# A change to a kernel

A Trainium2 kernel in raw Bass. Each change is traced through the code before it is run; then its result is given, and at the end why.

## The inputs

From the reference program:

~~~python
D_MODEL = 1024
BATCH = 1
SEQ = 256
DEPTH = 1
D_MIX = D_MODEL
ATTN_WIDTH = D_MIX // 2
HGRN_WIDTH = D_MIX - ATTN_WIDTH
ATTN_HEAD_DIM = 64
N_Q_HEADS = ATTN_WIDTH // ATTN_HEAD_DIM
N_KV_HEADS = 2
KV_WIDTH = N_KV_HEADS * ATTN_HEAD_DIM
WINDOW = 128
ATTN_BLOCK = 128
HGRN_HEAD_DIM = 128
N_HGRN_HEADS = HGRN_WIDTH // HGRN_HEAD_DIM
HGRN_CHUNK = 64
N_EXPERTS = 32
TOP_K = 4
D_EXPERT = D_MODEL
SWIGLU_LIMIT = 7.0
SWIGLU_ALPHA = 1.702
LN_EPS = 1e-5
RMS_EPS = 1e-6
DEEPNORM_ALPHA = (2.0 * DEPTH) ** 0.25
DEEPNORM_BETA = (8.0 * DEPTH) ** -0.25
IN_WIDTHS = (ATTN_WIDTH, KV_WIDTH, KV_WIDTH, HGRN_WIDTH, HGRN_WIDTH, HGRN_WIDTH, HGRN_WIDTH, HGRN_WIDTH)
IN_COLS = sum(IN_WIDTHS)
IN_SPLITS = tuple(int(c) for c in np.cumsum(IN_WIDTHS)[:-1])
kernel_name = 'hymba_swa_hgrn2_moe_encoder'
_drawn_inputs = setup_inputs
def setup_inputs(seed: int = 0) -> dict:
    key = jax.random.key(seed)
    ks = jax.random.split(key, 20)
    f32 = jnp.float32
    nrm = lambda k, shape, sc: jax.random.normal(k, shape, f32) * sc
    col_scale = jnp.concatenate([
        jnp.full((w,), sc, f32) for w, sc in zip(
            IN_WIDTHS, (1.0, 1.0, DEEPNORM_BETA, 1.0, DEEPNORM_BETA, 1.0, 1.0, 1.0))])
    return {
        'x': nrm(ks[0], (BATCH, SEQ, D_MODEL), 1.0),
        'emb_ln_g': 1.0 + nrm(ks[1], (D_MODEL,), 0.02),
        'emb_ln_b': nrm(ks[2], (D_MODEL,), 0.02),
        'w_in': nrm(ks[3], (DEPTH, D_MODEL, IN_COLS), D_MODEL ** -0.5) * col_scale,
        'attn_sink': nrm(ks[4], (DEPTH, N_Q_HEADS), 0.5),
        'hgrn_lb_logits': nrm(ks[5], (2, DEPTH + 1, HGRN_WIDTH), 0.1),
        'hgrn_norm_g': 1.0 + nrm(ks[6], (DEPTH, HGRN_WIDTH), 0.02),
        'w_out': nrm(ks[7], (DEPTH, D_MIX, D_MODEL), D_MIX ** -0.5 * DEEPNORM_BETA),
        'ln1_g': 1.0 + nrm(ks[8], (DEPTH, D_MODEL), 0.02),
        'ln1_b': nrm(ks[9], (DEPTH, D_MODEL), 0.02),
        'w_router': nrm(ks[10], (DEPTH, D_MODEL, N_EXPERTS), D_MODEL ** -0.5),
        'b_router': nrm(ks[11], (DEPTH, N_EXPERTS), 0.01),
        'w_up': nrm(ks[12], (DEPTH, N_EXPERTS, D_MODEL, 2 * D_EXPERT), D_MODEL ** -0.5),
        'b_up': nrm(ks[13], (DEPTH, N_EXPERTS, 2 * D_EXPERT), 0.01),
        'w_down': nrm(ks[14], (DEPTH, N_EXPERTS, D_EXPERT, D_MODEL), D_EXPERT ** -0.5 * DEEPNORM_BETA),
        'b_down': nrm(ks[15], (DEPTH, N_EXPERTS, D_MODEL), 0.01),
        'ln2_g': 1.0 + nrm(ks[16], (DEPTH, D_MODEL), 0.02),
        'ln2_b': nrm(ks[17], (DEPTH, D_MODEL), 0.02),
    }
def setup_inputs(seed=0):
    import zlib
    import numpy as np
    out = dict(_drawn_inputs(seed))
    spreads = {}
    factors = {'attn_sink': 4.59,
     'hgrn_norm_g': 4.64,
     'b_router': 2.935,
     'b_up': 8.0,
     'b_down': 8.0,
     'ln2_g': 2.864,
     'ln2_b': 2.874}
    for name, (base, spread) in spreads.items():
        noise = np.random.default_rng([zlib.crc32(name.encode()), seed]).standard_normal(out[name].shape)
        drawn = base * np.exp(spread * noise) if base else spread * noise
        out[name] = __import__('jax').numpy.asarray(drawn.astype(out[name].dtype))
    for name, factor in factors.items():
        out[name] = (out[name] * factor).astype(out[name].dtype)
    return out
~~~

## The kernel

This version passes the check below. Parts that the changes do not touch are left out, as marked.

~~~python
from contextlib import ExitStack
import concourse.bass as bass
from concourse import mybir
F32 = mybir.dt.float32
F32R = mybir.dt.float32r
BF16 = mybir.dt.bfloat16
I32 = mybir.dt.int32
U32 = mybir.dt.uint32
ALU = mybir.AluOpType
ACT = mybir.ActivationFunctionType
AX_X = mybir.AxisListType.X
P = 128
TOPK = 4
# ... lines 14 to 17 left out
DEEP_ALPHA = 2.0 ** 0.25
FAR = 1e30
NOT_HERE = 4096.0
SLOTS = 64
def counted(eng, sem):
    state = {"n": 0}
    def tick(ins):
        state["n"] += 1
        ins.then_inc(sem, 1)
    def settle():
        eng.wait_ge(sem, state["n"])
    def link(ins):
        tick(ins)
        settle()
    return link, tick, settle, state
def encoder_layer(nc, x, emb_ln_g, emb_ln_b, w_in, attn_sink, hgrn_lb_logits, hgrn_norm_g, w_out,
                  ln1_g, ln1_b, w_router, b_router, w_up, b_up, w_down, b_down, ln2_g, ln2_b, out):
    D = x.shape[2]
    KT = D // P
    TT = x.shape[1] // P
    TOK = TT * P
    NE = w_router.shape[2]
# ... lines 40 to 59 left out
    with ExitStack() as ctx:
        def sb(name, shape, dt=F32):
            return ctx.enter_context(nc.sbuf_tensor(name, shape, dt))
        def sem(name):
            return ctx.enter_context(nc.semaphore(name))
        bank = [ctx.enter_context(nc.psum_tensor(f"bank{i}", [P, 512], F32)) for i in range(8)]
# ... lines 66 to 71 left out
        hT = sb("hT", [P, KT, TOK])
# ... lines 73 to 95 left out
        X = sb("X", [P, TT, D])
        route = hT[:, :, :].rearrange("p k n -> p (k n)")
        hot = route[:, 0:2 * TT * TOPK * NE].rearrange("p (m t j e) -> p m t j e", m=2, t=TT, j=TOPK)
        pick = route[:, 512:512 + TT * SLOTS].rearrange("p (t n) -> p t n", t=TT)
# ... lines 100 to 113 left out
        lnp = lncat[:, 0:2 * D].rearrange("p (i n) -> p i n", i=2)
# ... lines 115 to 127 left out
        ident = sb("ident", [P, P])
        ident_a = sb("ident_a", [P, P])
        ones = sb("ones", [P, P])
        below = sb("below", [P, P])
        maskF = sb("maskF", [P, P])
        maskB = sb("maskB", [P, P])
        dist = sb("dist", [P, TT, TOK])
        iota_s = sb("iota_s", [P, 2, SLOTS])
        part = sb("part", [P, 1])
        epsc = sb("epsc", [P, 2])
        warm = sb("warm", [P, 1])
        normg = sb("normg", [P, HW])
# ... lines 140 to 147 stand in the diff
        lbs = sb("lbs", [P, 2, NH])
        lbe = sb("lbe", [P, 2, 2, NH])
        st = sb("st", [P, TT, 2, 6])
        mv = sb("mv", [P, TT, 2])
        rstd = sb("rstd", [P, TT])
# ... lines 153 to 157 left out
        lg = sb("lg", [P, TT, NE])
        m8 = sb("m8", [P, TT, 8])
        i8 = sb("i8", [P, TT, 8], U32)
        i8f = sb("i8f", [P, TT, 8])
        nm0 = sb("nm0", [P, TT])
        g4 = sb("g4", [P, TT, TOPK])
        gs = sb("gs", [P, TT])
        mask = sb("mask", [P, TT, NE])
        gate = sb("gate", [P, TT, NE])
        key = sb("key", [P, TT, NE])
        cnt = sb("cnt", [NE, 8])
        esel = sb("esel", [P, NPASS])
# ... lines 170 to 182 stand in the diff
                 "y_normed stored dve_step act_step pool_step tail_step").split()
        s = {n: sem(n) for n in names}
        win_in = [sem(f"win_in{i}") for i in range(WBUF)]
        proj_read = [sem(f"proj_read{i}") for i in range(len(GROUPS))]
        job_read = [sem(f"job_read{i}") for i in range(4)]
        chunk_in = [sem(f"chunk_in{i}") for i in range(BUFS)]
        BATCH = [(t, g) for t in range(TT) for g in range(NG)]
        def two(kind, b):
            return [(kind, b, 0), (kind, b, 1)]
        def two_of(name):
            return [("proj", name, 0), ("proj", name, 1)]
        STEPS = [("hT", 0, 0), ("hT", 0, 1), ("first", 0, 0), ("hT", 1, 0), ("hT", 1, 1), ("first", 0, 1), ("first", 1, 0)]
        STEPS += [("first", 1, 1), ("proj", "qa", 1), ("proj", "kv", 0)] + two_of("zf0") + two("score", 0) + two("score", 1)
        STEPS += two_of("zf1") + two("pT", 0) + two("score", 2)
        STEPS += two_of("qh") + two("pT", 1) + two("score", 3)
# ... lines 198 to 207 stand in the diff
            eng.wait_ge(s["job_done"], J[j] + 1)
        def job_is_read(eng, j):
            eng.wait_ge(job_read[J[j] % 4], J[j] // 4 + 1)
        def job_bank(j):
            return bank[J[j] % 4]
        def read(ins, j):
            ins.then_inc(job_read[J[j] % 4], 1)
        def proj_bank(name, i):
            return bank[4 + 2 * (GI[name] % 2) + i]
        def kpt(d):
            return hg[d]["Dl"].rearrange("p (t n) -> p t n", t=TT)
        def a_of(d):
            return hg[d]["A"][:, 0:TT * NH * HG_CHUNK].rearrange("p (t h n) -> p t h n", t=TT, h=NH)
        def unit_is_done(eng, name, half=1):
            eng.wait_ge(s["proj_done"], UI[name, half if (name, 1) in UI else 0] + 1)
# ... lines 223 to 282 left out
        def _(sp):
            for t in range(TT):
                sp.dma_start(X[:, t, :], x_v[:, t, :]).then_inc(s[f"x_in{t}"], 16)
            for u, (name, h) in enumerate(UNITS):
# ... lines 287 to 291 left out
                if u == 2:
                    for i, v in enumerate((emb_ln_g, emb_ln_b)):
                        sp.dma_start(lnp[:, i, :], v.partition_broadcast(P)).then_inc(s["emb_in"], 16)
# ... lines 295 to 311 left out
            sp.dma_start(lnp[:, 0, :], ln1_g[0].partition_broadcast(P)).then_inc(s["ln1_in"], 16)
            sp.dma_start(lnp[:, 1, :], ln1_b[0].partition_broadcast(P)).then_inc(s["ln1_in"], 16)
# ... lines 314 to 316 left out
            sp.wait_ge(s["job_done"], J["o", 1, 0] + 1)
# ... lines 318 to 323 left out
            for c in range(2):
                sp.dma_start(ysb[c * SLOTS:c * SLOTS + NE, :], b_down[0][:, c * 512:(c + 1) * 512]).then_inc(s["bias_in"], 16)
            sp.wait_ge(s["mix_done"], 2 * TT)
            load_chunk(sp, 7)
            sp.wait_ge(s["job_done"], J["catT", 3, 0] + 1)
            sp.wait_ge(s["x1_ready"], 2 * TT)
# ... lines 330 to 356 left out
            for t in range(TT):
                for n in range(2):
                    w = slice(n * D // 2, (n + 1) * D // 2)
                    sp.wait_ge(s["y_normed"], 2 * t + n + 1)
                    sp.dma_start(out_v[:, t, w], X[:, t, w]).then_inc(s["stored"], 16)
            sp.wait_ge(s["stored"], 16 * 2 * TT)
        @block.gpsimd
        def _(pool):
# ... lines 365 to 390 left out
            const(g.iota(iota_s[:, :, :], pattern=[[0, 2], [1, SLOTS]], base=0, channel_multiplier=0,
# ... lines 392 to 401 left out
        @block.scalar
        def _(act):
            a = nc.scalar
            link, tick, settle, _ = counted(act, s["act_step"])
# ... lines 406 to 411 stand in the diff
            def preload(f):
                link(a.activation(warm[:, :], epsc[:, 0:1], f))
            def turned(kind, t, i):
                job_is_done(act, (kind, t, i))
                read(a.copy(hT[:, 4 * i:4 * i + 4, t * P:(t + 1) * P],
                            job_bank((kind, t, i))[:, :].rearrange("p (k n) -> p k n", k=4)), (kind, t, i))
# ... lines 418 to 420 left out
            act.wait_ge(s["hT_params"], 1)
            for t in range(TT):
                if t == 1:
                    ln_std(0, 1)
                job_is_done(act, ("hT", t, 0))
                for k in range(4):
                    ins = a.activation(hT[:, k, t * P:(t + 1) * P], job_bank(("hT", t, 0))[:, k * P:(k + 1) * P],
# ... lines 428 to 433 left out
            def high(u):
# ... lines 435 to 437 left out
                a.copy(w_high(u), w_raw(u)).then_inc(s["w_high_ready"], 1)
            high(1)
            for i in range(2):
                for t in range(TT):
                    job_is_read(act, ("hT", t, i))
                a.copy(h_high[:, 4 * i:4 * i + 4, :], hT[:, 4 * i:4 * i + 4, :]).then_inc(s["h_high_ready"], 1)
# ... lines 444 to 448 left out
            act.dma_start(wr[:, :, :], w_router[0].rearrange("(k p) n -> p k n", p=P)).then_inc(s["par_in"], 16)
            act.dma_start(br[:, :], b_router[0].partition_broadcast(P)).then_inc(s["par_in"], 16)
# ... lines 451 to 529 left out
            for t in range(TT):
                job_is_done(act, ("o", t, 0))
                for h in range(NH):
                    w = slice(h * P, (h + 1) * P)
                    ins = a.activation(scanm[:, t * HW + h * P:t * HW + (h + 1) * P], job_bank(("o", t, 0))[:, w], ACT.Square,
                                       accum_out=ssq[:, t, h:h + 1])
                    tick(ins)
                settle()
                a.activation(rr[:, t, :], ssq[:, t, :], ACT.Sqrt, bias=epsc[:, 1:2], scale=1.0 / P).then_inc(s["rms_std"], 1)
                if t == 0:
                    job_is_done(act, ("catT", 2, 0))
                    read(a.copy(hT[:, 4:8, 0:P], job_bank(("catT", 2, 0))[:, :].rearrange("p (k n) -> p k n", k=4)),
                         ("catT", 2, 0))
# ... lines 543 to 550 stand in the diff
                a.activation(g4[:, t, :], m8[:, t, 0:TOPK], ACT.Exp, bias=nm0[:, t:t + 1],
                             accum_out=gs[:, t:t + 1]).then_inc(s["g4_ready"], 1)
            def tokens_out(p):
                act.wait_ge(s["gath_done"], p + 1)
                a.copy(xg, bank[0][:, :]).then_inc(s["xg_ready"], 1)
# ... lines 556 to 559 left out
            def activated(p):
                for n in range(2):
                    act.wait_ge(s["glu_ready"], 2 * p + n + 1)
                    w = slice(n * 256, n * 256 + 256)
                    a.activation(sig[:, w], glu[:, w], ACT.Sigmoid, scale=SIG_ALPHA).then_inc(s["sig_ready"], 1)
            def summed(used, b=2):
                act.wait_ge(s["chunk_used"], used)
                a.copy(ysb, bank[b][:, :]).then_inc(s["y_ready"], 1)
# ... lines 568 to 585 left out
            act.sem_inc(s["put_ready"], 1)
            act.sem_inc(s["y_ready"], 1)
# ... lines 588 to 604 left out
        def _(dve):
            v = nc.vector
            link, tick, settle, vstate = counted(dve, s["dve_step"])
            def norm_stats(src, t):
                for h in range(2):
                    tick(v.bn_stats(st[:, t, h, :], src[:, t, h * 512:(h + 1) * 512]))
                settle()
                v.bn_aggr(mv[:, t, :], st[:, t, :, :]).then_inc(s["var_ready"], 1)
            def turned(kind, t, i):
                job_is_done(dve, (kind, t, i))
                read(v.tensor_copy(hT[:, 4 * i:4 * i + 4, t * P:(t + 1) * P],
                                   job_bank((kind, t, i))[:, :].rearrange("p (k n) -> p k n", k=4)), (kind, t, i))
            def centred(t):
                dve.wait_ge(s["std_ready"], t + 1)
                link(v.reciprocal(rstd[:, t:t + 1], rstd[:, t:t + 1]))
                v.tensor_scalar(X[:, t, :], X[:, t, :], mv[:, t, 0:1], rstd[:, t:t + 1], ALU.subtract,
                                ALU.mult).then_inc(s["h_ready"], 1)
            def scaled_out(t):
                job_is_done(dve, ("hT", t, 1))
                for k in range(4):
                    ins = v.tensor_scalar(hT[:, 4 + k, t * P:(t + 1) * P], job_bank(("hT", t, 1))[:, k * P:(k + 1) * P],
                                          embT[:, 0, 4 + k:5 + k], embT[:, 1, 4 + k:5 + k], ALU.mult, ALU.add)
                    if k < 3:
                        tick(ins)
                    if k == 2:
                        settle()
                read(ins, ("hT", t, 1))
            dve.wait_ge(s["x_in0"], 16)
            norm_stats(X, 0)
            centred(0)
            dve.wait_ge(s["lb_ps"], 1)
            v.tensor_copy(embT[:, :, :], bank[7][:, 16:32].rearrange("p (m k) -> p m k", m=2)).then_inc(s["hT_params"], 1)
            dve.wait_ge(s["x_in1"], 16)
            norm_stats(X, 1)
            dve.wait_ge(s["hT_params"], 1)
# ... lines 640 to 645 stand in the diff
                dve.wait_ge(s["w_high_ready"], u - SPLIT[0] + 1)
                v.tensor_tensor(w_low(u), w_raw(u), w_high(u).bitcast(F32), ALU.subtract).then_inc(s["w_low_ready"], 1)
            low(1)
            for i in range(2):
                dve.wait_ge(s["h_high_ready"], i + 1)
                for t in range(TT):
                    job_is_read(dve, ("hT", t, i))
                k4 = slice(4 * i, 4 * i + 4)
                v.tensor_tensor(h_low[:, k4, :], hT[:, k4, :], h_high[:, k4, :].bitcast(F32),
                                ALU.subtract).then_inc(s["h_low_ready"], 1)
            low(2)
            def embedded(t):
                link(v.tensor_tensor(X[:, t, :], X[:, t, :], lnp[:, 0, :], ALU.mult))
                link(v.tensor_tensor(X[:, t, :], X[:, t, :], lnp[:, 1, :], ALU.add))
            link(v.tensor_tensor(lbs[:, :, :], lbt[:, :, 0, :], lbt[:, :, 1, :], ALU.max))
            v.tensor_tensor(lbe[:, :, :, :], lbt[:, :, :, :],
                            lbs[:, :, :].unsqueeze(2).broadcast_to([P, 2, 2, NH]), ALU.subtract).then_inc(s["lbm_ready"], 1)
# ... lines 663 to 681 left out
                    tick(v.tensor_copy(kpad[o * DH:(o + 1) * DH, g, o, :], proj_bank("kv", 0)[g * DH:(g + 1) * DH, 0:TOK]))
            tick(v.tensor_copy(va[:, :, :], proj_bank("kv", 1)[:, 0:TOK].rearrange("p (t n) -> p t n", t=TT)))
            settle()
            dve.sem_inc(proj_read[GI["kv"]], 1)
            low(5)
            low(6)
            def bias_rest(r, n):
                dve.wait_ge(s["bup_split"], 2 * n - 1)
                v.tensor_tensor(braw[r, :], braw[r, :], bsplit16[r, :], ALU.subtract).then_inc(s["bias_left"], 1)
            def cseq(ap):
                return ap.rearrange("p (c n) -> p c n", n=HG_CHUNK)
            def gates(d):
# ... lines 694 to 699 left out
                v.tensor_scalar(B["k"], B["qe"], -1.0, 1.0, ALU.mult, ALU.add).then_inc(s["logf_ready"], 1)
            def rescaled(d):
# ... lines 702 to 708 left out
                v.tensor_tensor(cseq(B["A"]), C3, C3[:, :, ref:ref + 1].broadcast_to(shape),
                                ALU.subtract).then_inc(s["exps_in"], 1)
                v.tensor_tensor(cseq(B["Dl"]), C3[:, :, last:last + 1].broadcast_to(shape), C3,
                                ALU.subtract).then_inc(s["exps_in"], 1)
            def q_in():
# ... lines 714 to 717 left out
                dve.sem_inc(proj_read[GI["qh"]], 1)
            def scaled(d):
# ... lines 720 to 723 left out
                v.tensor_tensor(B["kp"], B["kp"], B["k"], ALU.mult).then_inc(s["kpT_ready"], 1)
                v.tensor_tensor(B["qrel"], B["qrel"], qhT, ALU.mult).then_inc(s["aT_ready"], 1)
                v.tensor_tensor(B["krel"], B["krel"], B["k"], ALU.mult).then_inc(s["aT_ready"], 1)
                tick(v.memset(a_of(d), 0.0))
                settle()
                v.tensor_tensor(B["qe"], B["qe"], qhT, ALU.mult).then_inc(s["S_ready"], 1)
            def scores(b):
# ... lines 731 to 752 left out
                v.tensor_scalar(nm[:, b % 2, :], mx[:, :], -1.0, None, ALU.mult).then_inc(s["mx_ready"], 1)
            def shared(b):
# ... lines 755 to 758 left out
                v.tensor_tensor(sc, sc, rden[:, b % 2, :].unsqueeze(2).broadcast_to([P, QPG, TOK]),
                                ALU.mult).then_inc(s["prob_shared"], 1)
# ... lines 761 to 797 left out
            unit_is_done(dve, "ih")
            tick(v.tensor_copy(ih[:, 0, :], proj_bank("ih", 0)[:, :]))
            v.tensor_copy(ih[:, 1, :], proj_bank("ih", 1)[:, :]).then_inc(proj_read[GI["ih"]], 1)
            shared(3)
            bias_rest(slice(0, 3 * NE), 1)
# ... lines 803 to 808 stand in the diff
            for t in range(TT):
                dve.wait_ge(s["zg_sig"], t + 1)
                link(v.tensor_tensor(gz[:, t, :], gz[:, t, :], proj_bank("zg", t)[:, :], ALU.mult))
                link(v.tensor_tensor(gz[:, t, :], gz[:, t, :], normg[:, :], ALU.mult))
            dve.sem_inc(proj_read[GI["zg"]], 1)
# ... lines 814 to 819 stand in the diff
                for h in range(NH):
                    tick(v.scalar_tensor_tensor(
                        out=rec[:, t, h * P:(h + 1) * P],
                        in0=job_bank(("o", t, 0))[:, h * P:(h + 1) * P],
                        scalar=rr[:, t, h:h + 1], in1=gz[:, t, h * P:(h + 1) * P], op0=ALU.mult, op1=ALU.mult))
                settle()
                dve.sem_inc(s["rec_cat"], 1)
                dve.sem_inc(job_read[J["o", t, 0] % 4], 1)
# ... lines 828 to 880 stand in the diff
            for t in range(TT):
                tick(v.tensor_tensor(hot[:, 1, t, :, :], hot[:, 0, t, :, :],
                                     g4[:, t, :].unsqueeze(2).broadcast_to([P, TOPK, NE]), ALU.mult))
            settle()
            v.tensor_reduce(gate[:, :, :], hot[:, 1, :, :, :].rearrange("p t j e -> p t e j"), AX_X,
                            ALU.add).then_inc(s["gate_ready"], 1)
            link(v.tensor_copy(cnt[:, 0:1], bank[7][0:NE, 0:1]))
            for i in range(1, TOK // SLOTS):
                tick(v.tensor_scalar(cnt[:, i:i + 1], cnt[:, 0:1], float(SLOTS * i + 1), None, ALU.is_ge))
            settle()
            v.tensor_reduce(cnt[:, 4:5], cnt[:, 1:4], AX_X, ALU.add).then_inc(s["ex_ready"], 1)
            dve.wait_ge(s["route_done"], 1)
            tick(v.tensor_copy(keyT, bank[5][0:NE, 0:TOK]))
            for c in range(2):
                tick(v.tensor_copy(putT[c * SLOTS:c * SLOTS + NE, :], bank[5][0:NE, TOK:2 * TOK]))
            link(v.tensor_scalar(cnt[:, 5:6], bank[7][0:NE, 1:2], float(NE), None, ALU.add))
# ... lines 897 to 906 left out
            dve.sem_inc(s["sel_ready"], 1)
# ... lines 908 to 910 left out
            v.tensor_scalar(plan[0:1, NPASS:NPASS + 1], bank[4][0:1, NPASS:NPASS + 1], float(NE), None,
                            ALU.add).then_inc(s["plan_ready"], 1)
            v.tensor_scalar(plan[0:1, NPASS + 1:NPASS + 2], bank[4][0:1, NPASS:NPASS + 1], float(NE - 1), None,
                            ALU.add).then_inc(s["plan_ready"], 1)
# ... lines 915 to 917 left out
            dve.sem_inc(s["plan_read"], 1)
            done = vstate["n"]
            def expert_pass(p, here, following, first=False, last=False):
                dve.wait_ge(s["put_ps"], p + 1)
                for t in range(TT):
                    v.tensor_scalar(gpick[:, t, :], iota_s[:, :, :].rearrange("p a n -> p (a n)"),
                                    keyp[:, t, here], gatep[:, t, here],
                                    ALU.is_equal, ALU.mult).then_inc(s["picked"], 1)
                dve.wait_ge(s["gath_done"], p + 1)
                dve.wait_ge(s["chunk_used"], used(up_at(0, 0)) if first else p * CHUNKS + used(up_at(1, 0)) - CHUNKS)
                for t in range(0 if last else TT):
                    v.tensor_scalar(pick[:, t, :], iota_s[:, 0, :], keyp[:, t, following], None,
                                    ALU.is_equal).then_inc(s["picked"], 1)
                if not last:
                    v.tensor_copy(bsel[:, :], esel[:, following].broadcast_to([P, SLOTS])).then_inc(s["picked"], 1)
                for n in range(2):
                    dve.wait_ge(s["chunk_used"], used(up_at(0, UPC - 1)) if first else p * CHUNKS + used(up_at(1, UPC - 1)) - CHUNKS)
# ... lines 935 to 938 left out
                for n in range(2):
# ... lines 940 to 942 left out
                    v.scalar_tensor_tensor(out=lin[:, w], in0=lin[:, w], scalar=1.0, in1=glu[:, w],
                                           op0=ALU.add, op1=ALU.mult).then_inc(s["dve_step"], 1)
                    dve.wait_ge(s["dve_step"], done + 2 * p + n + 1)
                    dve.wait_ge(s["sig_ready"], 2 * p + n + 1)
                    v.tensor_tensor(act_[:, w], lin[:, w], sig[:, w], ALU.mult).then_inc(s["act_ready"], 1)
# ... lines 948 to 955 left out
            for t in range(TT):
# ... lines 957 to 960 left out
                v.bn_aggr(mv[:, t, :], st[:, t, :, :]).then_inc(s["var_ready"], 1)
            for t in range(TT):
                dve.wait_ge(s["var_ready"], 2 * TT + t + 1)
# ... lines 964 to 967 left out
                dve.wait_ge(s["std_ready"], 2 * TT + t + 1)
                t3(v.reciprocal(rstd[:, t:t + 1], rstd[:, t:t + 1]))
                s3()
                for n in range(2):
                    w = slice(n * 512, n * 512 + 512)
                    v.scalar_tensor_tensor(out=X[:, t, w], in0=X[:, t, w], scalar=rstd[:, t:t + 1],
                                           in1=ln2p[:, 1, w], op0=ALU.mult, op1=ALU.add).then_inc(s["y_normed"], 1)
        @block.tensor
        def _(pe):
            mm = nc.tensor.matmul
            tr = nc.tensor.transpose
            pe.wait_ge(s["consts"], IDENT_CONSTS)
            def turn(b, src, tiles):
                for n, (t, k) in enumerate(tiles):
                    ins = tr(b[:, n * P:(n + 1) * P], src[:, t, k * P:(k + 1) * P], ident[:, :])
                return ins
# ... lines 984 to 990 stand in the diff
                    pe.wait_ge(s["lbm_ready"], 1)
                if half == 0 and g >= 2:
                    pe.wait_ge(proj_read[g - 2], 1)
                w = w_raw(u).rearrange("p (k n) -> p k n", k=KT)
                pe.wait_ge(win_in[u % WBUF], 16 * (u // WBUF + 1))
                def products(outs, columns=True):
                    for k in range(KT):
                        for out, wc, hc in outs:
                            ops = (w[:, k, wc], hT[:, k, hc])
                            ins = mm(out, *(ops if columns else ops[::-1]), start=(k == 0), stop=(k == KT - 1))
                    return ins
                def rounded(outs, columns=True):
                    high, low = (x.rearrange("p (k n) -> p k n", k=KT) for x in (w_high(u), w_low(u)))
                    for i, (wp, hp) in enumerate(((high, h_high), (low, h_high), (high, h_low))):
                        if i == 0:
                            pe.wait_ge(s["w_high_ready"], u - SPLIT[0] + 1)
                            pe.wait_ge(s["h_high_ready"], 2)
                        elif i == 1:
                            pe.wait_ge(s["w_low_ready"], u - SPLIT[0] + 1)
                        else:
                            pe.wait_ge(s["h_low_ready"], 2)
# ... lines 1012 to 1042 left out
            def mix_out(t, part_, n):
# ... lines 1044 to 1056 left out
                if part_ == 1:
                    ins.then_inc(s["mix_done"], 1)
# ... lines 1059 to 1092 left out
            def chunk_states(i):
                for h in range(NH):
                    w = slice(h * P, (h + 1) * P)
                    for d in range(2):
                        c = chunk_of(d, i)
                        r = chunk_rows(c)
                        ins = mm(job_bank(("kv", d, i))[:, w], kpt(d)[r, c // 2, w], ih[r, c // 2, w], start=True, stop=True)
                        if h == NH - 1:
                            ins.then_inc(s["job_done"], 1)
            for step in STEPS:
                kind, d, i = step
                if kind == "first":
                    first_unit(d, i)
                    continue
                if kind == "proj":
                    project(d, i)
                    continue
                if kind == "mix":
# ... lines 1111 to 1123 stand in the diff
                b = job_bank(step)
                if kind in ("score", "kv") and J[step] >= 3:
                    pe.wait_ge(job_read[(J[step] + 1) % 4], (J[step] + 1) // 4)
                if J[step] >= 4:
# ... lines 1128 to 1141 stand in the diff
                    ins = turn(b, rec, [(d - 2, k) for k in range(4)])
                elif kind == "score":
                    if step == ("score", 0, 0):
                        pe.wait_ge(proj_read[GI["qa"]], 1)
                        pe.wait_ge(proj_read[GI["kv"]], 1)
                    scores_of(d)
                    continue
                elif kind == "pT":
                    pe.wait_ge(s["prob_shared"], d + 1)
                    for q in range(2):
                        for kt in range(TT):
                            src = score[d % 2][:, (2 * i + q) * TOK + kt * P:(2 * i + q) * TOK + (kt + 1) * P]
                            ins = tr(b[:, q * TOK + kt * P:q * TOK + (kt + 1) * P], src, ident[:, :])
                elif kind == "pv":
# ... lines 1156 to 1163 left out
                elif kind == "kpT":
                    pe.wait_ge(s["kpT_ready"], d + 1)
                    for h in range(NH):
                        ins = tr(b[:, h * P:(h + 1) * P], hg[d]["kp"][:, h * TOK + i * P:h * TOK + (i + 1) * P], ident[:, :])
                elif kind == "aT":
                    pe.wait_ge(s["aT_ready"], 2 * d + 2)
                    for h in range(NH):
                        for c in (0, 1):
                            w = slice(h * TOK + (2 * i + c) * HG_CHUNK, h * TOK + (2 * i + c + 1) * HG_CHUNK)
                            ins = mm(b[chunk_rows(c), h * HG_CHUNK:(h + 1) * HG_CHUNK], hg[d]["krel"][:, w], hg[d]["qrel"][:, w],
                                     start=True, stop=True)
                elif kind == "kv":
                    for way in range(2):
                        job_is_read(pe, ("kpT", way, chunk_of(way, i) // 2))
# ... lines 1178 to 1196 stand in the diff
                    tr(bank[5][0:NE, t * P:(t + 1) * P], key[:, t, :], ident[:, :])
                    tr(bank[5][0:NE, TOK + t * P:TOK + (t + 1) * P], gate[:, t, :], ident[:, :])
                mm(bank[7][0:NE, 1:2], below[0:NE, 0:NE], cnt[:, 4:5], start=True, stop=True).then_inc(s["route_done"], 1)
            def passes():
                pe.wait_ge(s["sel_ready"], 1)
                for t in range(TT):
                    w = slice(t * P, (t + 1) * P)
                    o = slice(128 + t * NPASS, 128 + (t + 1) * NPASS)
                    mm(bank[6][:, o], keyT[:, w], esel[0:NE, :], start=True, stop=False)
                    mm(bank[6][:, o], ones[0:NE, :], base[:, :], start=False, stop=True)
# ... lines 1207 to 1215 stand in the diff
            def gather_turned(p):
                pe.wait_ge(s["xg_ready"], p + 1)
                for i in range(4):
                    ins = tr(bank[1][:, i * P:(i + 1) * P], xg[:, i::4], ident[:, :])
                ins.then_inc(s["xT_ps"], 1)
            def scatter(start=False, last=False):
                for q in range(4):
                    r = slice((q % 2) * SLOTS, (q % 2 + 1) * SLOTS)
                    ins = mm(bank[4 + q][:, :], putT[r, (q // 2) * P:(q // 2 + 1) * P], ysb[r, :], start=start, stop=last)
                    if last:
                        ins.then_inc(s["scat_done"], 1)
            def residual():
                for q in range(4):
                    mm(bank[4 + q][:, :], ident_a[:, :], X[:, q // 2, (q % 2) * 512:(q % 2 + 1) * 512], start=False, stop=False)
# ... lines 1230 to 1278 left out
            def gates_turned(p, b=2):
                pe.wait_ge(s["picked"], NPICK * p + TT + 1 + TT)
# ... lines 1281 to 1283 left out
            def gather_next(p):
                pe.wait_ge(s["picked"], NPICK * p + 2 * TT + 2 + TT)
# ... lines 1286 to 1293 left out
            def down(p, last=False, turning=None):
# ... lines 1295 to 1297 left out
                for i in range(DNC):
# ... lines 1299 to 1301 left out
                    for a in range(4):
                        if i == DNC - 1 and a == 2:
                            if last:
                                pe.wait_ge(s["last_in"], 16)
                            elif not isinstance(p, int):
                                pe.wait_ge(s["half_in"], 16 * p + 16)
                        at = a * P + i * SLOTS
                        for c in range(2):
                            ins = mm(bank[1 if last else 2][c * SLOTS:(c + 1) * SLOTS, :], actT[:, at:at + SLOTS],
# ... lines 1311 to 1313 left out
            def expert_pass(p):
                down(p - 1)
                gather_next(p)
                act_turned(p)
                gather_turned(p + 1)
# ... lines 1319 to 1330 stand in the diff
            keep_warm(bank[0], 3)
            pe.sem_inc(s["chunk_used"], DNC)
            hidden(0)
            put_back(0)
            gates_turned(0)
# ... lines 1336 to 1341 left out
            for b in UP_HOME:
                pe.sem_inc(chunk_in[b], 16 * (FIXED + 1 - seen[b]))
            for b in DOWN_HOME:
                pe.sem_inc(chunk_in[b], 16 * (FIXED - seen[b]))
            pe.sem_inc(s["half_in"], 16 * FIXED)
# ... lines 1347 to 1378 left out
~~~

## The check

Each version is built for the chip and then run in the instruction-level simulator with its race detector on. The run must end, and the outputs must be finite and agree with the reference within bounds. A version can fail by a data race, a semaphore race, a deadlock, NaN or inf, wrong values, a read of memory that it has not written, or a refusal by the build. The simulator fills memory that was never written with NaN and refuses most reads of bytes that still belong to an earlier tile.

## Change 1, to the kernel above

~~~diff
--- before.py
+++ after.py
@@ -140,8 +140,11 @@
         wr = sb("wr", [P, KT, NE])
         br = sb("br", [P, NE])
         sink = sb("sink", [P, HQ])
-        rows = sb("rows", [32, P])
+        rows = sb("rows", [48, P])
         embT = sb("embT", [P, 2, KT])
+        lnT = sb("lnT", [P, 2, KT])
+        gb = sb("gb", [P, 2, NE])
+        nsg = sb("nsg", [P, NE])
         lbt = sb("lbt", [P, 2, 2, NH])
         lb = sb("lb", [P, 2, NH])
         oml = sb("oml", [P, 2, NH])
@@ -170,13 +173,14 @@
         base = sb("base", [NE, NPASS])
         plan = sb("plan", [1, NPASS + 2], I32)
         xg = dist[:, :, :].rearrange("p t n -> p (t n)")
+        wtmp = dist[:, 0, :].rearrange("p (k e) -> p k e", k=KT)
         bsel = sb("bsel", [P, SLOTS], BF16)
         trio = sb("trio", [P, NE])
         putT = sb("putT", [P, TOK])
         names = ("x_in0 x_in1 emb_in rows_in ln1_in ln2_in par_in "
                  "wout_in bias_in braw_in bias_left bup_split bup_in zeroed consts h_ready lb_ps proj_done job_done logf_ready logf_in exps_in "
                  "k_ready var_ready std_ready zg_sig mx_ready prob_ready prob_shared rec_cat rms_std mix_half "
-                 "mix_done hT_params h_high_ready h_low_ready w_high_ready w_low_ready x1_ready logit_done top_ready g4_ready mask_ready gate_ready "
+                 "mix_done hT_params h_high_ready h_low_ready w_high_ready w_low_ready gsum_in pre_ready x1_ready logit_done top_ready g4_ready mask_ready gate_ready "
                  "rank_done ex_ready route_done key_ready sel_ready plan_ps plan_ready lbm_ready lb_exp "
                  "kpT_ready aT_ready S_ready chunk_used picked put_ps gath_done xg_ready xT_ps actT_ps "
                  "half_in last_in scat_done plan_read put_ready xT_ready actT_ready y_ready glu_ready lin_ready sig_ready act_ready "
@@ -198,10 +202,11 @@
         STEPS += [("proj", "ih", 0), ("pv", 0, 0), ("proj", "ih", 1)] + two("pT", 2) + two("kpT", 0)
         STEPS += [("proj", "zg", 0)] + two("kpT", 1) + two("aT", 0) + two("aT", 1) + two("pT", 3)
         STEPS += [("proj", "zg", 1), ("pv", 1, 0), ("kv", 0, 0), ("kv", 1, 0)]
-        STEPS += [("kv", 0, 1), ("kv", 1, 1), ("mix", 1, (0, 0)), ("kv", 0, 2), ("kv", 1, 2), ("mix", 1, (0, 1))]
+        STEPS += [("kv", 0, 1), ("kv", 1, 1), ("mix", 1, (0, 0)), ("kv", 0, 2), ("kv", 1, 2), ("mix", 1, (0, 1)), ("gsum", 0, 0)]
         STEPS += [("o", 0, 0), ("mix", 0, (0, 0)), ("mix", 0, (0, 1)), ("catT", 2, 0), ("o", 1, 0)]
-        STEPS += [("mix", 0, (1, 0)), ("catT", 3, 0), ("mix", 0, (1, 1)), ("mix", 1, (1, 0)), ("mix", 1, (1, 1))]
-        STEPS += two("x1T", 0) + [("logit", 0, 0)] + two("x1T", 1) + [("logit", 1, 0)]
+        STEPS += [("mix", 0, (1, 0)), ("catT", 3, 0), ("mix", 0, (1, 1)), ("mix", 1, (1, 0))]
+        STEPS += two("x1T", 0) + [("mix", 1, (1, 1)), ("x1T", 1, 0), ("logit", 0, 0), ("x1T", 1, 1), ("logit", 0, 1)]
+        STEPS += two("logit", 1)
         jobs = [x for x in STEPS if x[0] not in ("first", "proj", "mix", "logit")]
         J = {j: n for n, j in enumerate(jobs)}
         def job_is_done(eng, j):
@@ -406,6 +411,8 @@
             act.dma_start(rows[0:16, :], hgrn_lb_logits.rearrange("d i (h p) -> (d i h) p", p=P)).then_inc(s["rows_in"], 16)
             act.dma_start(rows[16:24, :], emb_ln_g.rearrange("(k p) -> k p", p=P)).then_inc(s["rows_in"], 16)
             act.dma_start(rows[24:32, :], emb_ln_b.rearrange("(k p) -> k p", p=P)).then_inc(s["rows_in"], 16)
+            act.dma_start(rows[32:40, :], ln1_g[0].rearrange("(k p) -> k p", p=P)).then_inc(s["rows_in"], 16)
+            act.dma_start(rows[40:48, :], ln1_b[0].rearrange("(k p) -> k p", p=P)).then_inc(s["rows_in"], 16)
             def ln_std(n, t):
                 act.wait_ge(s["var_ready"], 2 * n + t + 1)
                 a.activation(rstd[:, t:t + 1], mv[:, t, 1:2], ACT.Sqrt, bias=epsc[:, 0:1]).then_inc(s["std_ready"], 1)
@@ -543,8 +550,9 @@
             ln_std(1, 0)
             turned("x1T", 0, 0)
             turned("x1T", 0, 1)
+            turned("x1T", 1, 0)
             ln_std(1, 1)
-            turned("x1T", 1, 0)
+            turned("x1T", 1, 1)
             preload(ACT.Exp)
             act.wait_ge(s["top_ready"], 1)
             for t in range(TT):
@@ -640,6 +648,7 @@
             scaled_out(0)
             centred(1)
             tick(v.tensor_copy(lbt[:, :, :, :], bank[7][:, 0:16].rearrange("p (d i h) -> p d i h", d=2, i=2)))
+            tick(v.tensor_copy(lnT[:, :, :], bank[7][:, 32:48].rearrange("p (m k) -> p m k", m=2)))
             settle()
             scaled_out(1)
             def low(u):
@@ -803,6 +812,13 @@
             masked(0)
             masked(1)
             bias_rest(slice(2 * NE, 3 * NE), 2)
+            def each(i):
+                return lnT[:, i, :].unsqueeze(2).broadcast_to([P, KT, NE])
+            link(v.tensor_tensor(wtmp, wr[:, :, :], each(1), ALU.mult))
+            tick(v.tensor_reduce(gb[:, 1, :], wtmp.rearrange("p k e -> p e k"), AX_X, ALU.add))
+            link(v.tensor_tensor(wr[:, :, :], wr[:, :, :], each(0), ALU.mult))
+            link(v.tensor_reduce(gb[:, 0, :], wr[:, :, :].rearrange("p k e -> p e k"), AX_X, ALU.add))
+            dve.sem_inc(s["gsum_in"], 1)
             dve.wait_ge(s["bup_in"], 16)
             states(0, 0)
             states(1, 0)
@@ -814,6 +830,11 @@
             for i in range(1, NC - 1):
                 for d in range(2):
                     states(d, i)
+            job_is_done(dve, ("gsum", 0, 0))
+            gsum = job_bank(("gsum", 0, 0))
+            tick(v.tensor_scalar(nsg[:, :], gsum[:, 0:NE], -1.0, None, ALU.mult))
+            link(v.tensor_tensor(br[:, :], gsum[:, NE:2 * NE], br[:, :], ALU.add))
+            dve.sem_inc(job_read[J["gsum", 0, 0] % 4], 1)
             for t in range(TT):
                 dve.wait_ge(s["rms_std"], t + 1)
                 link(v.reciprocal(rr[:, t, :], rr[:, t, :]))
@@ -828,53 +849,78 @@
             job_is_done(dve, ("catT", 3, 0))
             read(v.tensor_copy(hT[:, 4:8, P:2 * P], job_bank(("catT", 3, 0))[:, :].rearrange("p (k n) -> p k n", k=4)),
                  ("catT", 3, 0))
+            def summed(t, n):
+                dve.wait_ge(s["mix_done"], 2 * t + n + 1)
+                w = slice(n * 512, n * 512 + 512)
+                v.scalar_tensor_tensor(out=X[:, t, w], in0=X[:, t, w], scalar=DEEP_ALPHA, in1=bank[4 + 2 * t + n][:, :],
+                                       op0=ALU.mult, op1=ALU.add).then_inc(s["pre_ready"], 1)
+                dve.wait_ge(s["pre_ready"], 2 * t + n + 1)
+                tick(v.bn_stats(st[:, t, n, :], X[:, t, w]))
+            def spread(t):
+                settle()
+                v.bn_aggr(mv[:, t, :], st[:, t, :, :]).then_inc(s["var_ready"], 1)
+                dve.wait_ge(s["var_ready"], TT + t + 1)
+            def centred_on(t, n):
+                job_is_done(dve, ("x1T", t, n))
+                w = slice(n * 512, n * 512 + 512)
+                tick(v.scalar_tensor_tensor(out=X[:, t, w], in0=X[:, t, w], scalar=mv[:, t, 0:1],
+                                            in1=lnp[:, 0, w], op0=ALU.subtract, op1=ALU.mult))
+            def inverted(t):
+                dve.wait_ge(s["std_ready"], TT + t + 1)
+                link(v.reciprocal(rstd[:, t:t + 1], rstd[:, t:t + 1]))
+            def normed(t, n):
+                w = slice(n * 512, n * 512 + 512)
+                v.scalar_tensor_tensor(out=X[:, t, w], in0=X[:, t, w], scalar=rstd[:, t:t + 1],
+                                       in1=lnp[:, 1, w], op0=ALU.mult, op1=ALU.add).then_inc(s["x1_ready"], 1)
             def logits(t):
                 dve.wait_ge(s["logit_done"], t + 1)
-                link(v.tensor_tensor(lg[:, t, :], bank[4 + t][:, 0:NE], br[:, :], ALU.add))
+                link(v.scalar_tensor_tensor(out=lg[:, t, :], in0=nsg[:, :], scalar=mv[:, t, 0:1], in1=bank[4 + t][:, 0:NE],
+                                            op0=ALU.mult, op1=ALU.add))
+                link(v.scalar_tensor_tensor(out=lg[:, t, :], in0=lg[:, t, :], scalar=rstd[:, t:t + 1], in1=br[:, :],
+                                            op0=ALU.mult, op1=ALU.add))
                 link(v.max(m8[:, t, :], lg[:, t, :]))
                 link(v.max_index(i8[:, t, :], m8[:, t, :], lg[:, t, :]))
+                link(v.tensor_copy(i8f[:, t, :], i8[:, t, :]))
+                link(v.tensor_tensor(hot[:, 0, t, :, :], iota_s[:, 0:1, 0:NE].broadcast_to([P, TOPK, NE]),
+                                     i8f[:, t, 0:TOPK].unsqueeze(2).broadcast_to([P, TOPK, NE]), ALU.is_equal))
+                v.tensor_reduce(mask[:, t, :], hot[:, 0, t, :, :].rearrange("p j e -> p e j"), AX_X,
+                                ALU.add).then_inc(s["mask_ready"], 1)
+            def keys(t):
+                dve.wait_ge(s["rank_done"], t + 1)
+                dve.wait_ge(s["mask_ready"], t + 1)
+                link(v.scalar_tensor_tensor(out=key[:, t, :], in0=bank[6][:, t * NE:(t + 1) * NE],
+                                            scalar=NOT_HERE, in1=mask[:, t, :], op0=ALU.add, op1=ALU.mult))
+                v.tensor_scalar(key[:, t, :], key[:, t, :], -NOT_HERE, None, ALU.add).then_inc(s["key_ready"], 1)
+                dve.wait_ge(s["key_ready"], t + 1)
+                v.tensor_scalar(pick[:, t, :], iota_s[:, 0, :], key[:, t, 0:1], None, ALU.is_equal).then_inc(s["picked"], 1)
+            dve.wait_ge(s["ln1_in"], 32)
+            summed(0, 0)
+            summed(0, 1)
+            spread(0)
+            summed(1, 0)
+            centred_on(0, 0)
+            centred_on(0, 1)
+            inverted(0)
+            normed(0, 0)
+            normed(0, 1)
+            summed(1, 1)
+            spread(1)
+            centred_on(1, 0)
+            centred_on(1, 1)
+            settle()
+            inverted(1)
+            logits(0)
+            normed(1, 0)
+            logits(1)
+            normed(1, 1)
+            keys(0)
+            keys(1)
+            v.tensor_copy(bsel[:, :], trio[:, 0:1].broadcast_to([P, SLOTS])).then_inc(s["picked"], 1)
+            for t in range(TT):
                 tick(v.tensor_scalar(nm0[:, t:t + 1], m8[:, t, 0:1], -1.0, None, ALU.mult))
-                link(v.tensor_copy(i8f[:, t, :], i8[:, t, :]))
-            for t in range(TT):
-                for n in range(2):
-                    dve.wait_ge(s["mix_done"], 2 * t + n + 1)
-                    w = slice(n * 512, n * 512 + 512)
-                    tick(v.scalar_tensor_tensor(out=X[:, t, w], in0=X[:, t, w], scalar=DEEP_ALPHA,
-                                                in1=bank[4 + 2 * t + n][:, :], op0=ALU.mult, op1=ALU.add))
-                settle()
-                norm_stats(X, t)
-                dve.wait_ge(s["var_ready"], TT + t + 1)
-                dve.wait_ge(s["ln1_in"], 32)
-                for n in range(2):
-                    w = slice(n * 512, n * 512 + 512)
-                    tick(v.scalar_tensor_tensor(out=X[:, t, w], in0=X[:, t, w], scalar=mv[:, t, 0:1],
-                                                in1=lnp[:, 0, w], op0=ALU.subtract, op1=ALU.mult))
-                    if n == 0:
-                        dve.wait_ge(s["std_ready"], TT + t + 1)
-                        tick(v.reciprocal(rstd[:, t:t + 1], rstd[:, t:t + 1]))
-                    settle()
-                    v.scalar_tensor_tensor(out=X[:, t, w], in0=X[:, t, w], scalar=rstd[:, t:t + 1],
-                                           in1=lnp[:, 1, w], op0=ALU.mult, op1=ALU.add).then_inc(s["x1_ready"], 1)
-            turned("x1T", 1, 1)
-            logits(0)
-            logits(1)
+            settle()
             dve.sem_inc(s["top_ready"], 1)
             four = [P, TT, TOPK, NE]
-            for t in range(TT):
-                tick(v.tensor_tensor(hot[:, 0, t, :, :], iota_s[:, 0:1, 0:NE].broadcast_to([P, TOPK, NE]),
-                                     i8f[:, t, 0:TOPK].unsqueeze(2).broadcast_to([P, TOPK, NE]), ALU.is_equal))
-            settle()
-            v.tensor_reduce(mask[:, :, :], hot[:, 0, :, :, :].rearrange("p t j e -> p t e j"), AX_X,
-                            ALU.add).then_inc(s["mask_ready"], 1)
-            dve.wait_ge(s["mask_ready"], 1)
-            dve.wait_ge(s["rank_done"], 1)
-            link(v.scalar_tensor_tensor(out=key[:, :, :], in0=bank[6][:, 0:TT * NE].rearrange("p (t e) -> p t e", t=TT),
-                                        scalar=NOT_HERE, in1=mask[:, :, :], op0=ALU.add, op1=ALU.mult))
-            v.tensor_scalar(key[:, :, :], key[:, :, :], -NOT_HERE, None, ALU.add).then_inc(s["key_ready"], 1)
-            dve.wait_ge(s["key_ready"], 1)
-            for t in range(TT):
-                v.tensor_scalar(pick[:, t, :], iota_s[:, 0, :], key[:, t, 0:1], None, ALU.is_equal).then_inc(s["picked"], 1)
-            v.tensor_copy(bsel[:, :], trio[:, 0:1].broadcast_to([P, SLOTS])).then_inc(s["picked"], 1)
             dve.wait_ge(s["g4_ready"], TT)
             link(v.reciprocal(gs[:, :], gs[:, :]))
             link(v.tensor_tensor(g4[:, :, :], g4[:, :, :], gs[:, :].unsqueeze(2).broadcast_to([P, TT, TOPK]), ALU.mult))
@@ -984,7 +1030,7 @@
             def keep_warm(b, n):
                 for _ in range(n):
                     mm(b[:, 0:P], ident[:, :], ident[:, :], start=True, stop=True)
-            WARM = {("hT", 0, 0): 14, ("x1T", 1, 0): 3, ("x1T", 1, 1): 4}
+            WARM = {("hT", 0, 0): 14}
             def project(name, half):
                 u, g = UI[name, half], GI[name]
                 if half == 0 and g == 1:
@@ -1111,13 +1157,12 @@
                     mix_out(d, *i)
                     continue
                 if kind == "logit":
-                    keep_warm(bank[4 + d], 5 * d)
-                    for hh in range(2):
-                        job_is_read(pe, ("x1T", d, hh))
-                    for k in range(KT):
+                    job_is_read(pe, ("x1T", d, i))
+                    for k in range(4 * i, 4 * i + 4):
                         ins = mm(bank[4 + d][:, 0:NE], hT[:, k, d * P:(d + 1) * P], wr[:, k, :],
                                  start=(k == 0), stop=(k == KT - 1))
-                    ins.then_inc(s["logit_done"], 1)
+                    if i == 1:
+                        ins.then_inc(s["logit_done"], 1)
                     continue
                 if kind == "score" and i == 1 or kind == "kv" and d == 1:
                     continue
@@ -1128,14 +1173,14 @@
                     pe.wait_ge(job_read[J[step] % 4], J[step] // 4)
                 keep_warm(b, WARM.get(step, 0) // 2)
                 if step == ("hT", 0, 0):
-                    pe.wait_ge(s["rows_in"], 48)
-                    tr(bank[7][:, 0:32], rows[:, :], ident[0:32, 0:32]).then_inc(s["lb_ps"], 1)
+                    pe.wait_ge(s["rows_in"], 80)
+                    tr(bank[7][:, 0:48], rows[:, :], ident[0:48, 0:48]).then_inc(s["lb_ps"], 1)
                 keep_warm(b, WARM.get(step, 0) - WARM.get(step, 0) // 2)
                 if kind == "hT":
                     pe.wait_ge(s["h_ready"], d + 1)
                     ins = turn(b, X, [(d, 4 * i + k) for k in range(4)])
                 elif kind == "x1T":
-                    pe.wait_ge(s["x1_ready"], 2 * d + i + 1)
+                    pe.wait_ge(s["pre_ready"], 2 * d + i + 1)
                     ins = turn(b, X, [(d, 4 * i + k) for k in range(4)])
                 elif kind == "catT":
                     pe.wait_ge(s["rec_cat"], d - 1)
@@ -1178,19 +1223,26 @@
                     pe.wait_ge(proj_read[GI["ih"]], 1)
                     chunk_states(i)
                     continue
+                elif kind == "gsum":
+                    pe.wait_ge(s["gsum_in"], 1)
+                    ins = mm(b[:, 0:2 * NE], ones[:, :], gb[:, :, :].rearrange("p i e -> p (i e)"), start=True, stop=True)
                 elif kind == "o":
                     ins = recur(b, d)
                 ins.then_inc(s["job_done"], 1)
-            keep_warm(bank[6], 7)
-            pe.wait_ge(s["mask_ready"], 1)
             pe.wait_ge(s["consts"], CONSTS)
-            mm(bank[6][:, 0:NE], below[:, :], mask[:, 0, :], start=True, stop=True)
-            mm(bank[6][:, NE:2 * NE], ones[:, :], mask[:, 0, :], start=True, stop=False)
-            mm(bank[6][:, NE:2 * NE], below[:, :], mask[:, 1, :], start=False, stop=True)
             for t in range(TT):
-                ins = mm(bank[7][0:NE, 0:1], mask[:, t, :], ones[:, 0:1], start=(t == 0), stop=(t == TT - 1))
-            ins.then_inc(s["rank_done"], 1)
+                for hh in range(2):
+                    job_is_read(pe, ("x1T", t, hh))
+            for t in range(TT):
+                keep_warm(bank[0], 5)
+                pe.wait_ge(s["mask_ready"], t + 1)
+                mm(bank[6][:, t * NE:(t + 1) * NE], below[:, :], mask[:, t, :], start=(t == 0), stop=True)
+                if t == 0:
+                    mm(bank[6][:, NE:2 * NE], ones[:, :], mask[:, 0, :], start=True, stop=False)
+                mm(bank[7][0:NE, 0:1], mask[:, t, :], ones[:, 0:1], start=(t == 0),
+                   stop=(t == TT - 1)).then_inc(s["rank_done"], 1)
             def places():
+                pe.wait_ge(s["picked"], TT + 1)
                 pe.wait_ge(s["gate_ready"], 1)
                 pe.wait_ge(s["ex_ready"], 1)
                 for t in range(TT):
@@ -1207,9 +1259,13 @@
                     mm(bank[6][:, 256 + t * NPASS:256 + (t + 1) * NPASS], putT[0:NE, w], esel[0:NE, :], start=True, stop=True)
                 mm(bank[4][0:1, 0:NPASS], part[0:NE, 0:1], esel[0:NE, :], start=True, stop=True)
                 mm(bank[4][0:1, NPASS:NPASS + 1], cnt[:, 4:5], ones[0:NE, 0:1], start=True, stop=True).then_inc(s["plan_ps"], 1)
-            def gather():
+            def gather(first=False):
                 for t in range(TT):
+                    if first:
+                        pe.wait_ge(s["picked"], t + 1)
                     for c in range(2):
+                        if first:
+                            pe.wait_ge(s["x1_ready"], (2, 2, 3, 4)[2 * t + c])
                         ins = mm(bank[0][c * SLOTS:(c + 1) * SLOTS, :], pick[:, t, :], X[:, t, c * 512:(c + 1) * 512],
                                  start=(t == 0), stop=(t == TT - 1))
                 ins.then_inc(s["gath_done"], 1)
@@ -1319,12 +1375,7 @@
                 put_back(p)
                 gates_turned(p)
                 hidden(p + 1)
-            for t in range(TT):
-                for hh in range(2):
-                    job_is_read(pe, ("x1T", t, hh))
-            keep_warm(bank[0], 4)
-            pe.wait_ge(s["picked"], TT + 1)
-            gather()
+            gather(first=True)
             pe.sem_inc(s["put_ps"], 1)
             keep_warm(bank[1], 3)
             gather_turned(0)
~~~

### Trace

**Step 1. Hunks in order.**
- `rows` grows to 48 partitions; `lnT`, `gb`, `nsg` are added (64 + 256 + 128 = 448 bytes per partition).
- `wtmp` aliases `dist[:, 0, :]`; semaphores `gsum_in` and `pre_ready` are added.
- STEPS: job `("gsum",0,0)` is inserted; `("mix",1,(1,1))` moves after `x1T 0`; each logit is split in two.
- ACT: two more DMAs on `rows_in`; `x1T(1,1)` is turned on ACT.
- DVE: `lnT` copy; `wr` scaled in place; column sums in `gb`; `nsg` and `br` taken from the gsum bank.
- DVE: residual sum, norm, logits and keys become per-tile helpers. `mask_ready`, `key_ready` and `rank_done` now count to 2.
- PE: WARM shrinks; half-logits; a 48-row transpose; x1T waits `pre_ready`; the rank loop is per tile; `places` and `gather(first=True)` get waits.

**Step 2. Parameter rows.** Five DMAs of 16 make 80, and PE waits `rows_in` 80. `tr(bank[7][:, 0:48], rows[:, :], ident[0:48, 0:48])` has matching shapes. Columns 32:40 hold ln1_g and 40:48 hold ln1_b, as the `(m k)` view with m=2, k=8 expects. The `lnT` copy follows the `lb_ps` wait and is settled. Bank 7's next projection user is behind `lbm_ready`, which DVE raises later. The bank is not overwritten early.

**Step 3. Router folding.** With z = alpha·x + mix, x1 = (z − mu)·rstd·g + b. So logit = rstd·(z·(g w) − mu·sum(g w)) + sum(b w) + br. `gb[:,1]` sums w·b from the unscaled `wr`; the in-place scaling follows, then `gb[:,0]` sums w·g. `ones` sums over partitions into 64 columns. `nsg` takes 0:32 negated, and `br` adds 32:64. `logits` computes nsg·mu + bank, then ·rstd + br. The algebra agrees. Each producer is linked before its consumer, and PE sees scaled `wr` because gsum waits `gsum_in` before any logit.

**Step 4. Is `wr` loaded, and `ones` written, before these earlier reads?** DVE now reads `wr` after `bias_rest(..., 2)`. No printed DVE line waits `par_in`; the deciding lines (451 to 529, 731 to 752 and others) are left out. `wtmp` overwrites `dist`, whose readers lie in left-out lines too; the later xg write by ACT is far behind. PE reads `ones` in gsum before its printed `CONSTS` wait, having waited only `IDENT_CONSTS`; the list of constants is left out. None of these can be settled from print. They remain residual risks.

**Step 5. Job slots.** gsum takes one J and one bank of 0..3. PE raises `job_done` once through the common tail, and DVE raises `job_read` once after a link. DVE has by then run `states` for i = 1, 2, and the kv jobs precede gsum on PE, so no slot is read out of turn. The four x1T jobs stay consecutive in J because mix and logit are not jobs, so waiting for all four frees banks 0..3 before `keep_warm(bank[0], 5)`.

**Step 6. Does the new order deadlock?** DVE: `summed(0,0)` and `(0,1)` need mix_done 1 and 2; `spread(0)` gives var_ready 3, which `ln_std(1,0)` awaits. `summed(1,0)` needs mix_done 3, placed on PE before x1T 0. `centred_on(0,·)` needs x1T(0,·), which needs pre_ready 1 and 2. `summed(1,1)` needs mix_done 4, after x1T(0,1) on PE. x1T(1,0) needs pre_ready 3 and x1T(1,1) needs 4, both already given. `inverted(1)` needs std_ready 4, after ACT's `turned("x1T",1,0)`. `logits(0)` needs logit_done 1, after x1T(1,1). Every wait points backwards.

**Step 7. X in place.** `summed` waits its own `pre_ready` before bn_stats. `centred_on(t,n)` overwrites X only after `job_is_done(dve, ("x1T", t, n))`, so the transpose has read it. `normed(0,·)` follows the link in `inverted(0)`, which settles the centring ticks; tile 1 has an explicit `settle()`. `x1_ready` rises 1, 2 for tile 0 and 3, 4 for tile 1, and the gather's (2, 2, 3, 4) covers each read.

**Step 8. hT aliases.** x1T 0 writes hT columns 0:128 while mix(1,(1,1)) is pending on tile 1's columns (its body is left out). Tile 0's mix products precede x1T 0 on PE, and the Trainium skill's TensorE page says MATMULs complete in program order. `hot[:,0,0]` is flat 0..127, that is hT[:,0,0:128], tile 0 only; it is written after logit_done 1, when its reads have finished. `hot[:,0,1]` is 128..255, written after logit_done 2. `pick` is 512..639, tile 0's k=2, written later still. The per-tile write of `hot` therefore does not hit operands still wanted.

**Step 9. PSUM 4 to 7.** Logit 0 writes bank 4 after ACT read x1T(0,0), hence after pre_ready 1, the read of bank 4. Logit 1 writes bank 5 after pre_ready 2 in the same way. Ranks write banks 6 and 7 after all x1T reads, hence after pre_ready 4. In bank 6 the second `start=True` clears bits, not data; columns 32:64 then hold ones·mask0, and t=1 adds below·mask1 with start False. The sums are right. `scalar_tensor_tensor` in `logits` has one PSUM input, which is legal.

**Step 10. Does `keys(0)` collide with PE in bank 6?** `keys(0)` waits `rank_done` 1 and reads bank[6][:, 0:32]. PE's t=1 matmul writes bank[6][:, 32:64] once mask_ready is 2, raised at the end of `logits(1)`. No semaphore orders these two; the PSUM page asks for guarding by bank and quadrant. The bytes are disjoint. In time, DVE runs `normed(1,1)` first, 512 fp32 columns with two tensor inputs: (512+151)/0.96 is about 690 ns. PE has only a 32-column matmul, and its five warm matmuls began after mask_ready 1, with `normed(1,0)` and all of `logits(1)` to run under. PE should be done before the read. A same-cycle collision is unlikely, though only timing separates them.

**Step 11. Remaining counters.** `picked` goes 1, 2 for the tiles and 3 for `bsel`; gather waits 1 and 2, `places` waits 3, so later NPICK thresholds are unchanged. `keys(1)` waits rank_done 2, which also covers the later read of bank 7 for `cnt`. `nm0` is settled before `top_ready`. The removed PE wait on `picked` 3 before the gather is replaced by these waits, and key's transposes sit behind `picked` 3.

**Step 12. Weighing.** No certain fault appears. The riskiest access is DVE's read of bank 6 against PE's t=1 write: columns differ and `normed(1,1)` separates them in time, but no wait does. After it come the unseen waits for `wr` and `ones`. Among the new in-place writes, the one on X is closed by `job_is_done(dve, ("x1T", t, n))`. The forecast is a pass, with a data race the main alternative.

Verdict before the run: it passes the check (chance of passing: 71 in 100).

### Result

The version failed with a data race.

~~~text
PsumBankConflict: PSUM bank conflict (core 0): PE WRITE(bank6) and the earlier DVE READ(bank6) both use PSUM bank 6, partitions 0-31, and nothing orders them: the earlier instruction is DVE instruction #203 and engine PE is only synchronized with DVE instructions through #201.
Prior Instruction I-1230 : DVE TensorScalarPtr wait:S[mask_ready]>=1 out=[dt.float32@key_set:[[64, 128], [1, 32]]] in=[dt.float32@bank6_set:[[512, 128], [1, 32]], 4096, dt.float32@mask_set:[[64, 128], [1, 32]]] op0=AluOpType.add reverse0=False op1=AluOpType.mult reverse1=False apply_transpose=False is_tensor_scalar_addr=False is_scalar_tensor_tensor=True is_tensor_tensor_scan=False negate_second_output=False  update:S[dve_step]++1
Current Instruction I-2432 :  PE Matmult wait:S[mask_ready]>=2 out=[dt.float32@bank6_set+32:[[512, 128], [1, 32]]] in=[dt.float32@mask_set+32:[[64, 128], [1, 32]], dt.float32@below_set:[[128, 128], [1, 128]]] start_tensor_calc=False stop_tensor_calc=True tile_size=(128, 128) tile_position=(0, 0) 
~~~

## Trying a fix

Step 10 found this: DVE #203, the bank6 read in `keys(0)`, and PE's t=1 write to bank6+32, with PE synced only through DVE #201. The repair can order them; waiting for both `rank_done` increments before either read does so and leaves the per-tile PE loop unchanged.

~~~diff
--- before.py
+++ after.py
@@ -887,5 +887,5 @@
                                 ALU.add).then_inc(s["mask_ready"], 1)
             def keys(t):
-                dve.wait_ge(s["rank_done"], t + 1)
+                dve.wait_ge(s["rank_done"], TT)
                 dve.wait_ge(s["mask_ready"], t + 1)
                 link(v.scalar_tensor_tensor(out=key[:, t, :], in0=bank[6][:, t * NE:(t + 1) * NE],
~~~

The second `rank_done` increment sits on the t=1 bank 7 matmul, issued after the last bank 6 write, so both key reads follow every rank write. PE needs only `mask_ready` 2, raised by `logits(1)` before `keys(0)`, so no cycle arises. No count changes. The remaining risk is a fault hidden behind the first one, in the gather, in `places` or in left-out lines; it looks modest. Chance of passing: 85 in 100.

The patched version passed the check.

The run confirms that this wait closes the race; the patched version was not run on a chip. It cures the fault by ordering both key reads after PE's t=1 write. With it, `keys(0)` no longer goes ahead on tile 0's ranks alone: it also waits for PE's t=1 matmul into bank 7, which carries the increment. A PE wait on `key_ready` 1 before that write would be another place. "the last bank 6 write" is the last rank write: `passes()` writes bank 6 later.

## Why change 1 failed

The deciding rule is on the PSUM page of the Trainium skill: engines must be ordered by bank and quadrant, even at disjoint columns. The kernel before the change raised `rank_done` once, after every rank matmul, so no rank matmul could still write bank 6 when DVE read it.

On a chip a real overlap gives `PSUM_COLLISION` and wrong data, by that page. Whether timing would bring the two together is not run.

The trace in hindsight. Step 10 named the exact pair and quoted the guard rule, then ended: "A same-cycle collision is unlikely, though only timing separates them." It let about 690 ns of `normed(1,1)` stand in for a wait. The sum, (512+151)/0.96, is right, but the formula is given for `tensor_tensor`, and the check asks for ordering, not for likely timing. The message also calls the DVE read the earlier access, while step 10 took PE's write to come first; whether that is simulated time is not stated.

Step 12 repeated the error: "No certain fault appears", although no printed wait orders the pair. The code showed it: `pe.wait_ge(s["mask_ready"], t + 1)` is the only wait in PE's rank loop, and `mask_ready` 2 precedes `keys(0)` in DVE order. The stated list of failures includes a data race, so an unordered pair on one bank and quadrant was enough to forecast a failure.

To carry over. When one handshake over a PSUM bank is split per tile, check that waits order every access by one engine to a bank and quadrant against the other engine's accesses to the same bank and quadrant, even at disjoint columns. An estimate of time between the two is not a wait.
